# Two-layer decoder with compressed, sliding-window attention, dense and expert feed-forward

A Trainium2 kernel in raw Bass, and a series of changes to it. Each change is traced through the code, then its result is given.

The kernel runs a decoder over 256 tokens as two 128-row tiles, with each engine's program written out by hand and ordered only by semaphores. Weights stream through a seven-slot `ring`; the Tensor engine projects into banks 0 to 3 and turns results through `bank[4]` and `bank[5]`. Even-numbered turns are copied out by the Scalar engine and counted in `moved_a`, odd-numbered ones by the Vector engine and counted in `moved_v`. The expert phase is a runtime loop of 8 or 16 passes: each pass gathers rows, runs seven gate/up steps and the output matmuls, and scatters the previous pass's result. Every buffer reuse in that loop is guarded by a counting semaphore whose target is linear in the pass index `i`.

## The inputs

The reference program's inputs, by name, type and shape:

~~~text
x: float32 [1, 256, 1024]
positions: int32 [1, 256]
w_in_a: float32 [1, 1024, 2608]
w_out_a: float32 [1, 1024, 1024]
cmp_pos: float32 [1, 2, 32, 64]
cmp_w1: float32 [1, 2, 2048, 256]
cmp_w2: float32 [1, 2, 256, 64]
w_kv_shared: float32 [1024, 256]
w_q_b: float32 [1, 1024, 1024]
w_out_b: float32 [1, 1024, 1024]
sinks_b: float32 [1, 16]
ln_g: float32 [2, 2, 1024]
ln_b: float32 [2, 2, 1024]
dense_w_in: float32 [1, 1024, 5632]
dense_w_out: float32 [1, 2816, 1024]
moe_router: float32 [1, 1024, 8]
moe_w_in: float32 [1, 8, 1024, 7168]
moe_w_out: float32 [1, 8, 3584, 1024]
~~~

## The kernel

This version passes the check below. Parts that the changes do not touch are left out, as marked.

~~~python
from contextlib import ExitStack
import concourse.bass as bass
from concourse import mybir
from concourse.bass import ds
F32 = mybir.dt.float32
BF16 = mybir.dt.bfloat16
I32 = mybir.dt.int32
ALU = mybir.AluOpType
ACT = mybir.ActivationFunctionType
X = mybir.AxisListType.X
P = 128
SEQ, D, HD = 256, 1024, 64
NT = SEQ // P
DC = D // P
ROT = HD // 4
ROPE_THETA = 500000.0
A_IN, A_KV = 2608, 256
CMP_STRIDE, CMP_HID = 16, 256
N_CMP = SEQ // CMP_STRIDE - 1
CMP_PAIRS = 16
FF, FFE, NE = 2816, 3584, 8
DENSE_COLS = 256
N_DENSE_IN = FF // DENSE_COLS
N_DENSE_OUT = -(-FF // (4 * P))
FT = FFE // 512
DEPTH = 2
ALPHA = float((2 * DEPTH) ** 0.25)
SCALE = HD ** -0.5
LN_EPS = 1e-5
NEG = -1e30
RING = 7
SLOT = 4096
TWO_PI_PARTS = (6.28125, 1.9350051879882812e-03, 3.0199159819e-07)
# ... lines 34 to 40 left out
ITEMS = weight_items()
N_FIRST = len(ITEMS)
EXPERT = []
# ... lines 44 to 48 left out
PER_EXPERT = len(EXPERT)
# ... lines 50 to 63 left out
JOBS_A = attention_jobs(("cmp", "slc", "win"))
JOBS_B = attention_jobs(("swa",))
PROJ_A = [(k, n, tt, w) for n, (k, w) in enumerate(
    [("cmpkv", 512), ("slckv", 512), ("winkv", 512), ("gate", 48), ("q0", 512), ("q1", 512)]) for tt in range(NT)]
PROJ_B = [(k, n, tt, w) for n, (k, w) in enumerate([("kv", 256), ("qb0", 512), ("qb1", 512)]) for tt in range(NT)]
TURNS = {"cmpkv": 2, "slckv": 1, "winkv": 1, "gate": 0, "q0": 2, "q1": 2, "kv": 1, "qb0": 0, "qb1": 2}
def decoder_kernel(nc, x, positions, w_in_a, w_out_a, cmp_pos, cmp_w1, cmp_w2, w_kv_shared, w_q_b, w_out_b,
                   sinks_b, ln_g, ln_b, dense_w_in, dense_w_out, moe_router, moe_w_in, moe_w_out, out):
    ctx = ExitStack()
    with ctx:
        def sb(name, shape, dt=F32):
            return ctx.enter_context(nc.sbuf_tensor(name, shape, dt))
        def sem(name):
            return ctx.enter_context(nc.semaphore(name))
# ... lines 78 to 158 left out
        bank = [ctx.enter_context(nc.psum_tensor(f"bank{i}", [P, 512], F32)) for i in range(8)]
        landed = [sem(f"landed{i}") for i in range(RING)]
        x_landed = sem("x_landed")
        pos_landed = sem("pos_landed")
        small_landed = sem("small_landed")
        ln_landed = sem("ln_landed")
        consts = sem("consts")
        consts_step = sem("consts_step")
        dve_step = sem("dve_step")
        trig_in = sem("trig_in")
        trig = sem("trig")
        turned = sem("turned")
        moved_a = sem("moved_a")
        moved_v = sem("moved_v")
        post = sem("post")
        projected = sem("projected")
        staged_a = sem("staged_a")
        staged_v = sem("staged_v")
        cmp_built = sem("cmp_built")
        cmp_hid = sem("cmp_hid")
        cmp_act = sem("cmp_act")
        cmp_kv = sem("cmp_kv")
# ... lines 181 to 225 left out
        def slot_of(n):
            return n % RING
        def use_of(n):
            return n // RING + 1
# ... lines 230 to 272 left out
        def weight(kind):
            return 64 if kind in ("out_a", "out_b") else 32
        def landed_value(n):
            return sum(weight(ITEMS[m][0]) for m in range(n + 1) if slot_of(m) == slot_of(n))
        BEFORE = [sum(weight(ITEMS[m][0]) for m in range(N_FIRST) if slot_of(m) == s) for s in range(RING)]
        def expert_slot(k):
            return slot_of(N_FIRST + k)
# ... lines 280 to 283 left out
        AT = {}
        for n, (kind, c) in enumerate(ITEMS):
            AT.setdefault(kind, n)
        def moved(eng, n):
            if n >= 0:
                eng.wait_ge(moved_v if n % 2 else moved_a, n // 2 + 1)
        T_X = 0
        T_A = T_X + 4
        first_a = [T_A + sum(TURNS[p[0]] for p in PROJ_A[:j]) for j in range(len(PROJ_A) + 1)]
        T_HID = first_a[-1]
        T_JA = T_HID + 1
        T_H1 = T_JA + len(JOBS_A)
        T_H2 = T_H1 + 4
        T_B = T_H2 + 4
        first_b = [T_B + sum(TURNS[p[0]] for p in PROJ_B[:j]) for j in range(len(PROJ_B) + 1)]
        T_JB = first_b[-1]
        T_H3 = T_JB + len(JOBS_B)
        T_END = T_H3 + 4
        def item_free(sp, n):
            kind, c = ITEMS[n]
            nth = n - AT[kind]
            if kind == "in_a":
                sp.wait_ge(projected, NT * (nth + 1))
            elif kind in ("kv", "q_b"):
                sp.wait_ge(projected, len(PROJ_A) + NT * (n - AT["kv"] + 1))
            elif kind == "cmp":
                sp.wait_ge(cmp_hid, c + 1)
            elif kind == "out_a":
                sp.wait_ge(mixed, NT * (c + 1))
# ... lines 313 to 320 left out
        def expert_free(sp, i, k):
            kind, f = EXPERT[k]
            if kind == "g":
                sp.wait_ge(e_g, i * FT + f + 1)
            elif kind == "u":
                sp.wait_ge(e_gu, i * FT + f + 1)
            elif f < FT - 1:
                sp.wait_ge(e_o, i * (FT - 1) + f + 1)
            else:
                sp.wait_ge(e_y, i + 1)
        block = ctx.enter_context(nc.Block())
        @block.sync
        def _(sp):
            for n, (kind, c) in enumerate(ITEMS):
                if n >= RING:
                    item_free(sp, n - RING)
                start_item(sp, n, kind, c)
            def expert_item(i, k, expert, peeled=False):
                kind, f = EXPERT[k]
                if k >= RING:
                    expert_free(sp, i, k - RING)
                elif peeled:
                    item_free(sp, N_FIRST + k - RING)
                else:
                    expert_free(sp, i - 1, k - RING + PER_EXPERT)
                s = expert_slot(k)
                if kind == "o":
                    src = e_out[ds(expert, 1), :, 4 * f:4 * f + 4, :].rearrange("e p c n -> (e p) c n")
                    dst = ring[:, s, :].rearrange("p (c n) -> p c n", c=4)
                else:
                    at = (kind == "u") * FFE + 512 * f
                    src = e_in[ds(expert, 1), :, :, at:at + 512].rearrange("e p c n -> (e p) c n")
                    dst = ring[:, s, :].rearrange("p (c n) -> p c n", c=DC)
                sp.dma_start(dst, src).then_inc(landed[s], 16)
            for k in range(PER_EXPERT):
                if k == RING:
                    sp.wait_ge(plan_ready, 1)
                    steps = sp.value_load(turns_i[0:1, 0:1], min_val=NE, max_val=2 * NE)
                expert_item(0, k, 0, True)
            with sp.Fori(1, steps) as i:
                for k in range(PER_EXPERT):
                    expert_item(i, k, i % NE)
            sp.wait_ge(h_ready, 4 * NT)
            sp.dma_start(out[0].rearrange("(t p) d -> p t d", p=P), h[:, :, :]).then_inc(done, 16)
            sp.wait_ge(done, 16)
        @block.gpsimd
        def _(pool):
            n = [0]
            def step(ins):
                n[0] += 1
                ins.then_inc(consts_step, 1)
                pool.wait_ge(consts_step, n[0])
            step(pool.memset(ident[:, :], 0.0))
            step(pool.affine_select(out=ident[:, :], in_=ident[:, :], compare_op=ALU.not_equal, fill=1.0, base=0,
                                    pattern=[[-1, P]], channel_multiplier=1))
            step(pool.tensor_copy(identb[:, :], ident[:, :]))
            for j in range(ROT // 2):
                step(pool.memset(freq[:, j:j + 1], float(ROPE_THETA ** (-2.0 * j / ROT))))
            step(pool.memset(causal[:, :, :], 0.0))
            step(pool.memset(window[:, :, :], 0.0))
            for m in (causal, window):
                step(pool.affine_select(out=m[:, 1, :], in_=m[:, 1, :], compare_op=ALU.is_ge, fill=NEG, base=0,
                                        pattern=[[-1, P]], channel_multiplier=1))
            step(pool.affine_select(out=window[:, 0, :], in_=window[:, 0, :], compare_op=ALU.is_ge, fill=NEG, base=-1,
                                    pattern=[[1, P]], channel_multiplier=-1))
            step(pool.memset(cmpmask[:, :, :, :], NEG))
            for tt in range(NT):
                for g in range(4):
                    part = cmpmask[:, tt, g, 16 * g:16 * g + 16]
                    step(pool.memset(part, 0.0))
                    step(pool.affine_select(out=part, in_=part, compare_op=ALU.is_ge, fill=NEG,
                                            base=P * tt - (2 * CMP_STRIDE - 1), pattern=[[-CMP_STRIDE, 16]],
                                            channel_multiplier=1))
            step(pool.memset(seen[:, :], 1.0))
            step(pool.affine_select(out=seen[:, 0:1], in_=seen[:, 0:1], compare_op=ALU.is_ge, fill=0.0,
                                    base=-(2 * CMP_STRIDE - 1), pattern=[[0, 1]], channel_multiplier=1))
            step(pool.memset(onesb[:, :], 1.0))
            step(pool.affine_select(out=earlier[:, :], in_=onesb[:, :], compare_op=ALU.is_ge, fill=0.0, base=-1,
                                    pattern=[[1, P]], channel_multiplier=-1))
            step(pool.iota(slots[:, :], [[1, P]], base=0, channel_multiplier=0, allow_small_or_imprecise_dtypes=True))
            step(pool.iota(order[:, :, :], [[0, NT], [-1, NE]], base=NE, channel_multiplier=0,
                           allow_small_or_imprecise_dtypes=True))
            step(pool.memset(cmp_in[:, :, :, :], 0.0))
            pool.memset(slotx[:, :, 16:17], -1.0).then_inc(consts, 1)
            pool.memset(gatex[:, :, 16:17], 0.0).then_inc(consts, 1)
        @block.scalar
        def _(act_e):
# ... lines 408 to 426 left out
            def copy_turned(n, dst):
                act_e.wait_ge(turned, n + 1)
                act_e.activation(dst, bank[4 + n % 2][:, :].rearrange("p (c n) -> p c n", c=dst.shape[1])
                                 if len(dst.shape) == 3 else bank[4 + n % 2][:, 0:dst.shape[1]], ACT.Copy)\
                     .then_inc(moved_a, 1)
            def turn_h(first):
                for n in range(first % 2, 4, 2):
                    tt, q = n // 2, n % 2
                    copy_turned(first + n, hT[:, 4 * q:4 * q + 4, tt * P:tt * P + P])
            turn_h(T_X)
            def stage_part(j, proj, base, nturn):
                kind, _, tt, w = proj[j]
                act_e.wait_ge(projected, base + j + 1)
                src = bank[j % 4]
                s = stage[:, j % 2, :]
                if j >= 2:
                    act_e.wait_ge(turned, nturn[j - 1])
                if kind == "cmpkv":
                    act_e.activation(s.rearrange("p (g a d) -> p g a d", g=8, a=2)[:, :, 0, :],
                                     src[:, :].rearrange("p (g d) -> p g d", g=8), ACT.Copy).then_inc(staged_a, 1)
                elif kind in ("slckv", "winkv", "kv"):
                    nk = w // 2
                    v = vw if kind == "winkv" else vs
                    act_e.activation(v[:, tt, 0:nk], src[:, nk:w], ACT.Copy)
                    act_e.activation(s[:, 0:nk].rearrange("p (g d) -> p g d", d=HD)[:, :, ROT:],
                                     src[:, 0:nk].rearrange("p (g d) -> p g d", d=HD)[:, :, ROT:], ACT.Copy)\
                         .then_inc(staged_a, 1)
                elif kind == "gate":
                    act_e.activation(gates[:, tt, :], src[:, 0:48], ACT.Sigmoid).then_inc(staged_a, 1)
                elif kind in ("q0", "q1"):
                    act_e.activation(s[:, 0:512].rearrange("p (r b d) -> p b r d", r=4, b=2),
                                     src[:, :].rearrange("p (b r d) -> p b r d", b=2, r=4), ACT.Copy)\
                         .then_inc(staged_a, 1)
                else:
                    b = int(kind[-1])
                    act_e.activation(s.rearrange("p (r b d) -> p b r d", r=8, b=2)[:, b, :, ROT:],
                                     src[:, :].rearrange("p (r d) -> p r d", r=8)[:, :, ROT:], ACT.Copy)\
                         .then_inc(staged_a, 1)
            def take_turned(j, proj, first):
                for t, n in enumerate(range(first[j], first[j + 1])):
                    if n % 2 == 0:
                        copy_projection(act_e, n, proj[j], t)
            def copy_projection(eng, n, p, t):
# ... lines 470 to 488 left out
                else:
                    act_e.activation(qrT[:, 4 * t:4 * t + 4, cols],
                                     src[:, :].rearrange("p (g n) -> p g n", g=4), ACT.Copy).then_inc(moved_a, 1)
            for j in range(len(PROJ_A) + 1):
                if j < len(PROJ_A):
                    stage_part(j, PROJ_A, 0, first_a)
                if j >= 1:
                    take_turned(j - 1, PROJ_A, first_a)
            act_e.wait_ge(cmp_hid, 2)
            act_e.activation(hid[0:64, :, :].rearrange("p a b -> p (a b)"), bank[6][0:64, :], ACT.Gelu_apprx_tanh)\
                 .then_inc(cmp_act, 1)
            if T_HID % 2 == 0:
                act_e.wait_ge(turned, T_HID + 1)
                for twice in range(2):
                    ins = act_e.activation(hidT.rearrange("p a c n -> p (a c) n")[:, :, 64 * twice:64 * twice + 64],
                                           bank[4][:, 0:256].rearrange("p (g n) -> p g n", g=4), ACT.Copy)
                ins.then_inc(moved_a, 1)
            act_e.wait_ge(cmp_kv, 1)
            act_e.activation(kcT, bank[7][:, 0:P], ACT.Copy).then_inc(kc_ready, 1)
            def attention(jobs, base, first, acc_base, swa):
                accs = acc_base
                for i in range(len(jobs) + 4):
                    if i < len(jobs):
                        _, pb, b, tt, h0, nh, w, _, _ = jobs[i]
                        act_e.wait_ge(shifted, base + i + 1)
                        if i >= 3:
                            act_e.wait_ge(turned, first + i - 2)
                        for k in range(nh):
                            ins = act_e.activation(ex[:, i % 3, k * w:k * w + w], bank[i % 4][:, k * w:k * w + w],
                                                   ACT.Exp, bias=nb[:, i % 4, k:k + 1], scale=SCALE,
                                                   accum_out=sums[:, i % 4, k:k + 1])
                        if swa:
                            ins = act_e.activation(es[:, i % 4, 0:nh], sn[:, i % 4, 0:nh], ACT.Exp)
                        ins.then_inc(expd, 1)
                    if 2 <= i < len(jobs) + 2 and (first + i - 2) % 2 == 0:
                        n = first + i - 2
                        act_e.wait_ge(turned, n + 1)
                        if i >= 4:
                            act_e.wait_ge(summed, base + i - 3)
                        act_e.activation(pT[:, n % 2, :], bank[4 + n % 2][:, :], ACT.Copy).then_inc(moved_a, 1)
                    if i >= 4:
                        _, pb, b, tt, _, _, _, _, closes = jobs[i - 4]
                        if closes:
                            act_e.wait_ge(summed, base + i - 3)
                            act_e.activation(hT[b * 64:b * 64 + 64, 4 * pb:4 * pb + 4, tt * P:tt * P + P],
                                             bank[6 + accs % 2][b * 64:b * 64 + 64, :].rearrange("p (r n) -> p r n", r=4),
                                             ACT.Copy).then_inc(heads_out, 1)
                            accs += 1
# ... lines 537 to 563 left out
            act_e.wait_ge(gap_ready, 1)
            act_e.activation(top[:, 5, :, :], top[:, 4, :, :], ACT.Exp).then_inc(gap_exp, 1)
            def take_rows(value):
                act_e.wait_ge(e_rows, value)
                act_e.activation(xgT[:, 0:4, :], bank[2][:, :].rearrange("p (c n) -> p c n", c=4), ACT.Copy)\
                     .then_inc(e_rows_a, 1)
            act_e.wait_ge(plan_ready, 1)
            steps = act_e.value_load(turns_i[0:1, 0:1], min_val=NE, max_val=2 * NE)
            take_rows(1)
            with act_e.Fori(0, steps) as i:
                for f in range(FT + 1):
                    if f < FT:
                        act_e.wait_ge(e_gu, i * FT + f + 1)
                        act_e.wait_ge(e_act, i * FT + max(f - 1, 0))
                        act_e.activation(esilu[:, f % 2, :], bank[2 * (f % 2)][:, :], ACT.Silu).then_inc(e_silu, 1)
                    if f >= 1 and (f - 1) % 2 == 0:
                        act_e.wait_ge(e_turned, i * FT + f)
                        act_e.activation(eactT[:, 0, :, :], bank[4][:, :].rearrange("p (c n) -> p c n", c=4), ACT.Copy)\
                             .then_inc(e_moved_a, 1)
                take_rows(i + 2)
                act_e.wait_ge(e_y, i + 1)
                act_e.activation(ysb[:, 0:512], bank[6][:, :], ACT.Copy).then_inc(e_y_a, 1)
            for tt in range(NT):
                act_e.wait_ge(var_ready, NT * 3 + tt + 1)
                act_e.activation(std[:, tt, 0:1], std[:, tt, 1:2], ACT.Sqrt).then_inc(std_ready, 1)
        @block.tensor
        def _(pe):
# ... lines 591 to 601 left out
            def turn_h(first):
                for n in range(4):
                    tt, q = n // 2, n % 2
                    turn(first + n, [h[:, tt, (4 * q + c) * P:(4 * q + c + 1) * P] for c in range(4)])
# ... lines 606 to 614 left out
            def project(j, proj, base, stage_item):
# ... lines 616 to 618 left out
                if base + j >= 4:
                    pe.wait_ge(staged_a, base + j - 3)
                    pe.wait_ge(staged_v, base + j - 3)
                wt = item(n, DC, w)
                for c in range(DC):
                    ins = pe.matmul(bank[j % 4][:, 0:w], hT[:, c, tt * P:tt * P + P], wt[:, c, :],
                                    start=(c == 0), stop=(c == DC - 1))
                ins.then_inc(projected, 1)
            def turn_projection(j, proj, base, first):
                kind, _, tt, w = proj[j]
                pe.wait_ge(staged_a, base + j + 1)
                pe.wait_ge(staged_v, base + j + 1)
                s = stage[:, j % 2, :]
                if kind == "cmpkv":
# ... lines 633 to 651 left out
            for kv in range(2):
# ... lines 653 to 655 left out
                for j in range(CMP_PAIRS):
                    ins = pe.matmul(bank[6][0:64, 256 * kv:256 * kv + 256], cmp_in[:, kv, j, :],
                                    item(n, 16, 256)[:, j, :], start=(j == 0), stop=(j == CMP_PAIRS - 1))
                ins.then_inc(cmp_hid, 1)
            pe.wait_ge(cmp_act, 1)
            turn(T_HID, [hid[0:64, kv, c * P:c * P + P] for kv in range(2) for c in range(2)])
# ... lines 662 to 665 left out
            for c in range(2):
                ins = pe.matmul(bank[7][:, P:2 * P], hidT[:, 1, c, :], w2[:, 1, c, :, :].rearrange("p a d -> p (a d)"),
                                start=(c == 0), stop=(c == 1))
            ins.then_inc(cmp_kv, 1)
            def attention(jobs, base, first, acc_base):
                accs = acc_base
                for i in range(len(jobs) + 3):
                    if i < len(jobs):
                        br, pb, b, tt, h0, nh, w, _, _ = jobs[i]
                        if base + i >= 4:
                            pe.wait_ge(expd, base + i - 3)
                        sc = bank[i % 4]
                        if br == "cmp":
                            mask = cmpmask[:, tt, 2 * pb + b, :]
                        else:
                            m = window if br == "swa" else causal
                            mask = m[:, 1, :] if tt == 0 else m[:, :, :].rearrange("p a n -> p (a n)")
                        mask = mask.rearrange("p (a n) -> p a n", a=1).to_broadcast([P, nh, w])
                        pe.matmul(sc[:, :], identb[:, :], mask, start=True, stop=False, skip_group_check=True)
                        q = qT if br == "cmp" else qrT
                        half = slice(64 * b, 64 * b + 64)
                        keys = {"cmp": kcT[half, :], "slc": ksT[half, pb, 0:w], "win": kwT[half, pb, 0:w],
                                "swa": ksT[half, 0, 0:w]}[br]
# ... lines 689 to 725 left out
            def next_h(k, first):
# ... lines 727 to 729 left out
                moved(pe, first + 3)
            pe.wait_ge(kc_ready, 1)
            pe.wait_ge(vc_ready, 1)
            attention(JOBS_A, 0, T_JA, 0)
# ... lines 734 to 781 left out
            pe.matmul(bank[7][:, 2 * NE:3 * NE], onesb[:, :], selb[:, 0, :], start=True, stop=False)
            pe.matmul(bank[7][:, 2 * NE:3 * NE], onesb[:, :], selb[:, 1, :], start=False, stop=True)\
              .then_inc(ranked, 1)
            def gather(value):
                pe.wait_ge(e_pick, value)
                for c in range(DC):
                    for tt in range(NT):
                        ins = pe.matmul(bank[2 + c // 4][:, (c % 4) * P:(c % 4) * P + P], h[:, tt, c * P:c * P + P],
                                        pick[:, tt, :], start=(tt == 0), stop=(tt == NT - 1))
                ins.then_inc(e_rows, 1)
            def scatter(i):
                pe.wait_ge(e_putT_moved, i)
                pe.wait_ge(e_y_a, i - 1)
                pe.wait_ge(e_y_v, i + 1)
                for n in range(4):
                    tt, half = n // 2, n % 2
                    if n >= 2:
                        pe.wait_ge(e_added, 4 * i + n - 4)
                    pe.matmul(bank[4 + n % 2][:, :], putT[:, tt, :], ysb[:, 512 * half:512 * half + 512],
                              start=True, stop=True).then_inc(e_back, 1)
            pe.wait_ge(plan_ready, 1)
            steps = pe.value_load(turns_i[0:1, 0:1], min_val=NE, max_val=2 * NE)
            gather(1)
            with pe.Fori(0, steps) as i:
                for f in range(FT + 2):
                    if f < FT:
                        if f == 0:
                            pe.wait_ge(e_rows_a, i + 1)
                            pe.wait_ge(e_rows_v, i + 1)
                        pe.wait_ge(e_act, i * FT + max(f - 1, 0))
                        for part, kind in enumerate("gu"):
                            k = EXPERT.index((kind, f))
                            s = expert_slot(k)
                            pe.wait_ge(landed[s], expert_landed(i, k))
                            w = ring[:, s, :].rearrange("p (c n) -> p c n", c=DC)
                            for c in range(DC):
                                ins = pe.matmul(bank[2 * (f % 2) + part][:, :], xgT[:, c, :], w[:, c, :],
                                                start=(c == 0), stop=(c == DC - 1))
                            ins.then_inc(e_g if part == 0 else e_gu, 1)
                    if f == 0:
                        scatter(i + 1)
                    if f >= 2:
                        k = EXPERT.index(("o", f - 2))
                        s = expert_slot(k)
                        pe.wait_ge(landed[s], expert_landed(i, k))
                        if f % 2 == 0:
                            pe.wait_ge(e_moved_a, i * ((FT + 1) // 2) + (f - 2) // 2 + 1)
                        else:
                            pe.wait_ge(e_moved_v, i * (FT // 2) + (f - 3) // 2 + 1)
                        w = ring[:, s, :].rearrange("p (c n) -> p c n", c=4)
                        for j in range(4):
                            for half in range(2):
                                ins = pe.matmul(bank[6 + half][:, :], eactT[:, f % 2, j, :],
                                                w[:, j, 512 * half:512 * half + 512],
                                                start=(f == 2 and j == 0), stop=(f == FT + 1 and j == 3))
                        ins.then_inc(e_o if f - 2 < FT - 1 else e_y, 1)
                    if 1 <= f <= FT:
                        pe.wait_ge(e_act, i * FT + f)
                        if f <= 2:
                            pe.wait_ge(e_added, 4 * i + 3 + f)
                        if f == 2:
                            pe.wait_ge(e_putT_moved, i + 1)
                        if f >= 3:
                            if f % 2:
                                pe.wait_ge(e_moved_a, i * ((FT + 1) // 2) + (f - 3) // 2 + 1)
                            else:
                                pe.wait_ge(e_moved_v, i * (FT // 2) + (f - 4) // 2 + 1)
                        for j in range(4):
                            ins = pe.transpose(bank[4 + (f - 1) % 2][:, j * P:j * P + P],
                                               act[:, (f - 1) % 2, j * P:j * P + P], ident[:, :])
                        ins.then_inc(e_turned, 1)
                    if f == FT:
                        pe.wait_ge(e_put, i + 1)
                        pe.wait_ge(e_moved_v, (i + 1) * (FT // 2))
                        for tt in range(NT):
                            ins = pe.transpose(bank[5][:, tt * P:tt * P + P], put[:, tt, :], ident[:, :])
                        ins.then_inc(e_putT, 1)
                        gather(i + 2)
            scatter(steps + 1)
        @block.vector
        def _(dve):
            n_step = [0]
            def step(ins):
                n_step[0] += 1
                ins.then_inc(dve_step, 1)
                dve.wait_ge(dve_step, n_step[0])
# ... lines 868 to 882 left out
            dve.tensor_copy(cc[:, :, 8:16], cc[:, :, 0:8])
            step(dve.tensor_scalar(ss[:, :, 8:16], ss[:, :, 0:8], -1.0, None, ALU.mult))
            dve.wait_ge(post, 1)
            dve.tensor_copy(posT[:, :, :], bank[7][:, 0:32].rearrange("p (v j) -> p v j", v=2))
            dve.wait_ge(small_landed, 16 * 7)
            step(dve.tensor_scalar(nsink[:, :], sink[:, :], -1.0, None, ALU.mult))
            def copy_turned(n, dst):
                dve.wait_ge(turned, n + 1)
                dve.tensor_copy(dst, bank[5][:, :].rearrange("p (c n) -> p c n", c=4)).then_inc(moved_v, 1)
            def turn_h(first):
                for n in range(1 - first % 2, 4, 2):
                    tt, q = n // 2, n % 2
                    copy_turned(first + n, hT[:, 4 * q:4 * q + 4, tt * P:tt * P + P])
            turn_h(T_X)
            def rotate(src, dst, tt, heads):
                wide = [P, heads, ROT]
                c = cc[:, tt, :].rearrange("p (a n) -> p a n", a=1).to_broadcast(wide)
# ... lines 900 to 906 left out
                return v.rearrange("p (b r) d -> p b r d", b=2) if len(dst.shape) == 4 else v
            def rot2_of(dst, heads, at):
                v = rot2[:, 0:heads, at:at + 8]
                return v.rearrange("p (b r) d -> p b r d", b=2) if len(dst.shape) == 4 else v
            def stage_part(j, proj, base, nturn):
                kind, _, tt, w = proj[j]
                if j >= 1:
                    dve.wait_ge(staged_v, base + j)
                dve.wait_ge(staged_a, base + j + 1)
                src = bank[j % 4]
                s = stage[:, j % 2, :]
                if j >= 2:
                    dve.wait_ge(turned, nturn[j - 1])
                if kind == "cmpkv":
                    dve.tensor_copy(s.rearrange("p (g a d) -> p g a d", g=8, a=2)[:, :, 1, :],
                                    src[:, :].rearrange("p (g d) -> p g d", g=8)).then_inc(staged_v, 1)
                elif kind in ("slckv", "winkv", "kv"):
                    nk = w // 2
                    rotate(src[:, 0:nk].rearrange("p (g d) -> p g d", d=HD)[:, :, 0:ROT],
                           s[:, 0:nk].rearrange("p (g d) -> p g d", d=HD)[:, :, 0:ROT], tt, nk // HD)\
                        .then_inc(staged_v, 1)
                elif kind == "gate":
                    dve.tensor_scalar(gates[:, tt, 0:16], gates[:, tt, 0:16], seen[:, tt:tt + 1], None, ALU.mult)\
                       .then_inc(staged_v, 1)
                elif kind in ("q0", "q1"):
                    dst = s[:, 512:1024].rearrange("p (r b d) -> p b r d", r=4, b=2)
                    dve.tensor_copy(dst[:, :, :, ROT:],
                                    src[:, :].rearrange("p (b r d) -> p b r d", b=2, r=4)[:, :, :, ROT:])
                    rotate(src[:, :].rearrange("p (r d) -> p r d", r=8)[:, :, 0:ROT], dst[:, :, :, 0:ROT], tt, 8)\
                        .then_inc(staged_v, 1)
                else:
                    b = int(kind[-1])
                    rotate(src[:, :].rearrange("p (r d) -> p r d", r=8)[:, :, 0:ROT],
                           s.rearrange("p (r b d) -> p b r d", r=8, b=2)[:, b, :, 0:ROT], tt, 8).then_inc(staged_v, 1)
            def take_turned(j, proj, first):
                kind, _, tt, _ = proj[j]
                cols = slice(tt * P, tt * P + P)
                for t, n in enumerate(range(first[j], first[j + 1])):
                    if n % 2 == 0:
                        continue
                    dve.wait_ge(turned, n + 1)
                    src = bank[5]
                    four = src[:, :].rearrange("p (g n) -> p g n", g=4)
                    if kind == "cmpkv":
                        lo = 1 if tt == 0 else 0
                        dve.tensor_copy(kcvT[0:64, t, :, cols], four[0:64])
                        ins = dve.tensor_copy(kcvT[64:128, t, :, tt * P + lo - 1:tt * P + P - 1], four[64:128, :, lo:])
                    elif kind in ("slckv", "winkv"):
                        ins = dve.tensor_copy((ksT if kind == "slckv" else kwT)[:, :, cols],
                                              src[:, 0:256].rearrange("p (g n) -> p g n", g=2))
                    elif kind in ("q0", "q1"):
                        pb = int(kind[-1])
                        ins = dve.tensor_copy((qrT if t else qT)[:, 4 * pb:4 * pb + 4, cols], four)
                    elif kind == "kv":
                        ins = dve.tensor_copy(ksT[:, 0, cols], src[:, 0:P])
                    else:
                        ins = dve.tensor_copy(qrT[:, 4 * t:4 * t + 4, cols], four)
                    ins.then_inc(moved_v, 1)
            for j in range(len(PROJ_A) + 1):
                if j < len(PROJ_A):
                    stage_part(j, PROJ_A, 0, first_a)
                if j >= 1:
                    take_turned(j - 1, PROJ_A, first_a)
            moved(dve, first_a[2] - 1)
            moved(dve, first_a[2] - 2)
            for kv in range(2):
                for g in range(4):
                    by_row = kcvT[:, kv, g, :].rearrange("p (n s two) -> p s n two", s=8, two=2)[:, :, :, 0]
                    for upper in range(2):
                        n0 = upper
                        pos = posT[:, kv, 8 * upper:8 * upper + 8].rearrange("p (j n) -> p j n", n=1)\
                            .to_broadcast([P, 8, N_CMP])
# ... lines 979 to 981 left out
            if T_HID % 2:
                dve.wait_ge(turned, T_HID + 1)
                for twice in range(2):
                    ins = dve.tensor_copy(hidT.rearrange("p a c n -> p (a c) n")[:, :, 64 * twice:64 * twice + 64],
                                          bank[5][:, 0:256].rearrange("p (g n) -> p g n", g=4))
                ins.then_inc(moved_v, 1)
            dve.wait_ge(kc_ready, 1)
            dve.tensor_copy(vc, bank[7][:, P:2 * P]).then_inc(vc_ready, 1)
            def attention(jobs, base, first, swa):
                for i in range(len(jobs) + 3):
                    if i < len(jobs):
                        br, pb, b, tt, h0, nh, w, _, _ = jobs[i]
                        dve.wait_ge(scored, base + i + 1)
                        step(dve.tensor_reduce(mx[:, i % 4, 0:nh], bank[i % 4][:, :].rearrange("p (k n) -> p k n", k=nh),
                                               X, ALU.max))
                        if swa:
                            h_at = 8 * b + 4 * pb + h0
                            step(dve.scalar_tensor_tensor(out=nb[:, i % 4, 0:nh], in0=mx[:, i % 4, 0:nh], scalar=-SCALE,
                                                          in1=nsink[:, h_at:h_at + nh], op0=ALU.mult, op1=ALU.min))
                            dve.tensor_tensor(sn[:, i % 4, 0:nh], sink[:, h_at:h_at + nh], nb[:, i % 4, 0:nh], ALU.add)\
                               .then_inc(shifted, 1)
                        else:
                            dve.tensor_scalar(nb[:, i % 4, 0:nh], mx[:, i % 4, 0:nh], -SCALE, None, ALU.mult)\
                               .then_inc(shifted, 1)
                    if 1 <= i <= len(jobs):
                        br, pb, b, tt, h0, nh, w, _, _ = jobs[i - 1]
                        m = (i - 1) % 4
                        dve.wait_ge(expd, base + i)
                        if swa:
                            step(dve.tensor_tensor(sums[:, m, 0:nh], sums[:, m, 0:nh], es[:, m, 0:nh], ALU.add))
                        step(dve.reciprocal(rg[:, m, 0:nh], sums[:, m, 0:nh]))
                        if not swa:
                            g_at = 16 * ("cmp", "slc", "win").index(br) + 4 * (2 * pb + b) + h0
                            step(dve.tensor_tensor(rg[:, m, 0:nh], rg[:, m, 0:nh], gates[:, tt, g_at:g_at + nh], ALU.mult))
                        e = ex[:, (i - 1) % 3, :].rearrange("p (k n) -> p k n", k=nh)
                        dve.tensor_tensor(e, e, rg[:, m, 0:nh].rearrange("p (k n) -> p k n", n=1).to_broadcast([P, nh, w]),
                                          ALU.mult).then_inc(normed, 1)
                    if 2 <= i < len(jobs) + 2 and (first + i - 2) % 2:
                        n = first + i - 2
                        dve.wait_ge(turned, n + 1)
                        if i >= 4:
                            dve.wait_ge(summed, base + i - 3)
                        dve.tensor_copy(pT[:, 1, :], bank[5][:, :]).then_inc(moved_v, 1)
            def norm(k, ready):
                dve.wait_ge(ln_landed, 32 * (k + 1))
                for tt in range(NT):
                    dve.bn_stats(stats[:, tt, 0, :], pre[:, tt, 0:512])
                    step(dve.bn_stats(stats[:, tt, 1, :], pre[:, tt, 512:1024]))
                    step(dve.bn_aggr(mv[:, tt, :], stats[:, tt, :, :].rearrange("p a b -> p (a b)")))
                    dve.tensor_scalar(std[:, tt, 1:2], mv[:, tt, 1:2], LN_EPS, None, ALU.add).then_inc(var_ready, 1)
                for tt in range(NT):
                    dve.wait_ge(std_ready, NT * k + tt + 1)
# ... lines 1034 to 1065 left out
            turn_h(T_H3)
            dve.tensor_scalar(pre[:, :, :], h[:, :, :], ALPHA, None, ALU.mult).then_inc(e_added, 1)
            logits, best, pick1, rest, pick2, sel, gw, tmp = (lg[:, k, :, :] for k in range(8))
            wide = [P, NT, NE]
# ... lines 1070 to 1093 left out
            dve.wait_ge(ranked, 1)
            step(dve.tensor_scalar(tmp, bank[7][:, 0:NT * NE].rearrange("p (t e) -> p t e", t=NT), 1.0, None, ALU.add))
            step(dve.tensor_tensor(tmp, tmp, sel, ALU.mult))
            dve.tensor_scalar(slotx[:, :, 0:NE], tmp, -1.0, None, ALU.add)
            step(dve.tensor_scalar(slotx[:, :, NE:2 * NE], tmp, -1.0 - P, None, ALU.add))
            step(dve.tensor_reduce(cnt[:, 0:1], bank[7][:, 2 * NE:3 * NE], X, ALU.max))
            step(dve.tensor_scalar(cnt[:, 1:2], cnt[:, 0:1], float(P), None, ALU.is_gt))
            dve.tensor_scalar(turns_i[:, :], cnt[:, 1:2], float(NE), float(NE), ALU.mult, ALU.add)\
               .then_inc(plan_ready, 1)
            def build_pick(at, value):
                dve.wait_ge(e_rows, value)
                for tt in range(NT):
                    ins = dve.tensor_scalar(pick[:, tt, :], slots[:, :], slotx[:, tt, at], None, ALU.is_equal)
                ins.then_inc(e_pick, 1)
            def take_rows(value):
                dve.wait_ge(e_rows, value)
                dve.tensor_copy(xgT[:, 4:8, :], bank[3][:, :].rearrange("p (c n) -> p c n", c=4)).then_inc(e_rows_v, 1)
            def add_back(i):
                dve.wait_ge(e_added, 4 * i - 3)
                for n in range(4):
                    tt, half = n // 2, n % 2
                    dve.wait_ge(e_back, 4 * i + n - 3)
                    cols = slice(512 * half, 512 * half + 512)
                    dve.tensor_tensor(pre[:, tt, cols], pre[:, tt, cols], bank[4 + n % 2][:, :], ALU.add)\
                       .then_inc(e_added, 1)
            dve.wait_ge(e_added, 1)
            dve.memset(ysb[:, 0:512], 0.0).then_inc(e_y_v, 1)
            dve.memset(ysb[:, 512:1024], 0.0).then_inc(e_y_v, 1)
            dve.memset(putT, 0.0).then_inc(e_putT_moved, 1)
            dve.wait_ge(plan_ready, 1)
            steps = dve.value_load(turns_i[0:1, 0:1], min_val=NE, max_val=2 * NE)
            build_pick(slice(0, 1), 0)
            take_rows(1)
            with dve.Fori(0, steps) as i:
                for f in range(FT + 1):
                    if f < FT:
                        dve.wait_ge(e_silu, i * FT + f + 1)
                        dve.wait_ge(e_turned, i * FT + max(f - 1, 0))
                        dve.tensor_tensor(act[:, f % 2, :], esilu[:, f % 2, :], bank[2 * (f % 2) + 1][:, :], ALU.mult)\
                           .then_inc(e_act, 1)
                    if f == 0:
                        add_back(i + 1)
                    if f == 3:
                        build_pick(ds(i + 1, 1), i + 1)
                        dve.wait_ge(e_putT, i)
                        for tt in range(NT):
                            ins = dve.tensor_scalar(put[:, tt, :], slots[:, :], slotx[:, tt, ds(i, 1)],
                                                    gatex[:, tt, ds(i, 1)], ALU.is_equal, ALU.mult)
                        ins.then_inc(e_put, 1)
                    if f >= 1 and (f - 1) % 2:
                        dve.wait_ge(e_turned, i * FT + f)
                        dve.tensor_copy(eactT[:, 1, :, :], bank[5][:, :].rearrange("p (c n) -> p c n", c=4))\
                           .then_inc(e_moved_v, 1)
                dve.wait_ge(e_putT, i + 1)
                dve.tensor_copy(putT, bank[5][:, 0:2 * P].rearrange("p (t n) -> p t n", t=NT)).then_inc(e_putT_moved, 1)
                take_rows(i + 2)
                dve.wait_ge(e_y, i + 1)
                dve.tensor_copy(ysb[:, 512:1024], bank[7][:, :]).then_inc(e_y_v, 1)
            add_back(steps + 1)
            dve.wait_ge(e_added, 4 * steps + 5)
            norm(3, 0)
_INS = ['x', 'positions', 'w_in_a', 'w_out_a', 'cmp_pos', 'cmp_w1', 'cmp_w2', 'w_kv_shared', 'w_q_b', 'w_out_b',
        'sinks_b', 'ln_g', 'ln_b', 'dense_w_in', 'dense_w_out', 'moe_router', 'moe_w_in', 'moe_w_out']
def kernel(**inputs):
# ... lines 1158 to 1163 left out
    for name in _INS:
        a = _np.ascontiguousarray(inputs[name])
        arrays[f"in_{name}_dram"] = a
        args.append(nc.dram_tensor(f"in_{name}_dram", a.shape, _mybir.dt.from_np(a.dtype), kind="ExternalInput").ap())
    args.append(nc.dram_tensor("out_0_dram", (1, SEQ, D), F32, kind="ExternalOutput").ap())
# ... lines 1169 to 1172 left out
~~~

## The check

Each version is built for the chip and then run in the instruction-level simulator with its race detector on. The run must end, and the outputs must be finite and agree with the reference within bounds. A version can fail by a data race (a PSUM bank conflict among them), a semaphore race, a deadlock, NaN or inf, wrong values, a read of memory that it has not written, or a refusal by the build. The simulator fills memory that was never written with NaN and refuses most reads of bytes that still belong to an earlier tile.

## Change 1, to the kernel above

~~~diff
--- before.py
+++ after.py
@@ -820,6 +820,8 @@
                             ins.then_inc(e_g if part == 0 else e_gu, 1)
                     if f == 0:
                         scatter(i + 1)
+                    if f == FT:
+                        gather(i + 2)
                     if f >= 2:
                         k = EXPERT.index(("o", f - 2))
                         s = expert_slot(k)
@@ -838,7 +840,7 @@
                     if 1 <= f <= FT:
                         pe.wait_ge(e_act, i * FT + f)
                         if f <= 2:
-                            pe.wait_ge(e_added, 4 * i + 3 + f)
+                            pe.wait_ge(e_added, 4 * i + 4)
                         if f == 2:
                             pe.wait_ge(e_putT_moved, i + 1)
                         if f >= 3:
@@ -856,7 +858,6 @@
                         for tt in range(NT):
                             ins = pe.transpose(bank[5][:, tt * P:tt * P + P], put[:, tt, :], ident[:, :])
                         ins.then_inc(e_putT, 1)
-                        gather(i + 2)
             scatter(steps + 1)
         @block.vector
         def _(dve):
~~~

The change issues `gather(i + 2)` at the start of the `f == FT` work instead of its end, and makes the `e_added` wait `4 * i + 4` for both early transposes. Two things are to be checked: whether banks 2 and 3 have been fully read before `gather` writes them, and whether `add_back` has finished reading `bank[5]` before the `f == 2` transposes write it.

`FT` is 7 and step `f` fills `bank[2 * (f % 2) + part]`, so banks 2 and 3 are last filled at `f` = 5. The Vector multiply of that step waits for the Silu that read bank 2, reads bank 3 itself, and raises `e_act` to 7i+6. At `f` = 6 the Tensor engine waits for exactly that value before its transposes, so the gather at `f` = 7 follows both reads. `take_rows` rewrites `xgT` only after `e_rows`. Matmuls complete in program order, so the `f` = 6 matmuls that read `xgT` are done by then.

`e_added` is 4i+1 when pass `i` starts, and `add_back(i + 1)` raises it to 4i+5. The value 4i+4 covers the third addition, on `bank[4]`, which is what `f` = 1 needs. The fourth reads `bank[5]`. Before the `f` = 2 transposes the Tensor engine also waits for `e_act` at 7i+2, the multiply of `f` = 1. That multiply stands behind all four additions on the Vector engine. `e_act` is raised when that multiply completes, and the Vector engine's queue is strict FIFO, so the additions ahead of it are complete and `bank[5]` has been read.

Verdict: it passes the check.

Result: the version passed the check.

## Change 2, to the kernel above

This one passes the check and is taken as given; a later change starts from it.

~~~diff
--- before.py
+++ after.py
@@ -1101,7 +1101,8 @@
             dve.tensor_scalar(turns_i[:, :], cnt[:, 1:2], float(NE), float(NE), ALU.mult, ALU.add)\
                .then_inc(plan_ready, 1)
             def build_pick(at, value):
-                dve.wait_ge(e_rows, value)
+                if value is not None:
+                    dve.wait_ge(e_rows, value)
                 for tt in range(NT):
                     ins = dve.tensor_scalar(pick[:, tt, :], slots[:, :], slotx[:, tt, at], None, ALU.is_equal)
                 ins.then_inc(e_pick, 1)
~~~

## Change 3, on top of change 1

~~~diff
--- before.py
+++ after.py
@@ -430,7 +430,7 @@
                                  if len(dst.shape) == 3 else bank[4 + n % 2][:, 0:dst.shape[1]], ACT.Copy)\
                      .then_inc(moved_a, 1)
             def turn_h(first):
-                for n in range(first % 2, 4, 2):
+                for n in range(0, 4, 2):
                     tt, q = n // 2, n % 2
                     copy_turned(first + n, hT[:, 4 * q:4 * q + 4, tt * P:tt * P + P])
             turn_h(T_X)
@@ -494,7 +494,7 @@
                     stage_part(j, PROJ_A, 0, first_a)
                 if j >= 1:
                     take_turned(j - 1, PROJ_A, first_a)
-            act_e.wait_ge(cmp_hid, 2)
+            act_e.wait_ge(cmp_hid, 1)
             act_e.activation(hid[0:64, :, :].rearrange("p a b -> p (a b)"), bank[6][0:64, :], ACT.Gelu_apprx_tanh)\
                  .then_inc(cmp_act, 1)
             if T_HID % 2 == 0:
@@ -513,6 +513,8 @@
                         act_e.wait_ge(shifted, base + i + 1)
                         if i >= 3:
                             act_e.wait_ge(turned, first + i - 2)
+                        elif i == 0:
+                            moved(act_e, first - 1)
                         for k in range(nh):
                             ins = act_e.activation(ex[:, i % 3, k * w:k * w + w], bank[i % 4][:, k * w:k * w + w],
                                                    ACT.Exp, bias=nb[:, i % 4, k:k + 1], scale=SCALE,
@@ -674,6 +676,9 @@
                         br, pb, b, tt, h0, nh, w, _, _ = jobs[i]
                         if base + i >= 4:
                             pe.wait_ge(expd, base + i - 3)
+                        else:
+                            pe.wait_ge(staged_a, len(PROJ_A))
+                            pe.wait_ge(staged_v, len(PROJ_A))
                         sc = bank[i % 4]
                         if br == "cmp":
                             mask = cmpmask[:, tt, 2 * pb + b, :]
@@ -791,12 +796,12 @@
                 ins.then_inc(e_rows, 1)
             def scatter(i):
                 pe.wait_ge(e_putT_moved, i)
-                pe.wait_ge(e_y_a, i - 1)
-                pe.wait_ge(e_y_v, i + 1)
+                pe.wait_ge(e_y_a, i)
+                pe.wait_ge(e_y_v, i)
                 for n in range(4):
                     tt, half = n // 2, n % 2
                     if n >= 2:
-                        pe.wait_ge(e_added, 4 * i + n - 4)
+                        pe.wait_ge(e_added, 4 * i + n - 2 - 3)
                     pe.matmul(bank[4 + n % 2][:, :], putT[:, tt, :], ysb[:, 512 * half:512 * half + 512],
                               start=True, stop=True).then_inc(e_back, 1)
             pe.wait_ge(plan_ready, 1)
@@ -891,7 +896,7 @@
                 dve.wait_ge(turned, n + 1)
                 dve.tensor_copy(dst, bank[5][:, :].rearrange("p (c n) -> p c n", c=4)).then_inc(moved_v, 1)
             def turn_h(first):
-                for n in range(1 - first % 2, 4, 2):
+                for n in range(1, 4, 2):
                     tt, q = n // 2, n % 2
                     copy_turned(first + n, hT[:, 4 * q:4 * q + 4, tt * P:tt * P + P])
             turn_h(T_X)
@@ -911,9 +916,7 @@
                 return v.rearrange("p (b r) d -> p b r d", b=2) if len(dst.shape) == 4 else v
             def stage_part(j, proj, base, nturn):
                 kind, _, tt, w = proj[j]
-                if j >= 1:
-                    dve.wait_ge(staged_v, base + j)
-                dve.wait_ge(staged_a, base + j + 1)
+                dve.wait_ge(projected, base + j + 1)
                 src = bank[j % 4]
                 s = stage[:, j % 2, :]
                 if j >= 2:
@@ -927,6 +930,7 @@
                            s[:, 0:nk].rearrange("p (g d) -> p g d", d=HD)[:, :, 0:ROT], tt, nk // HD)\
                         .then_inc(staged_v, 1)
                 elif kind == "gate":
+                    dve.wait_ge(staged_a, base + j + 1)
                     dve.tensor_scalar(gates[:, tt, 0:16], gates[:, tt, 0:16], seen[:, tt:tt + 1], None, ALU.mult)\
                        .then_inc(staged_v, 1)
                 elif kind in ("q0", "q1"):
@@ -970,6 +974,7 @@
                     take_turned(j - 1, PROJ_A, first_a)
             moved(dve, first_a[2] - 1)
             moved(dve, first_a[2] - 2)
+            step(dve.tensor_copy(top[:, 0, :, :], top[:, 0, :, :])) if False else None
             for kv in range(2):
                 for g in range(4):
                     by_row = kcvT[:, kv, g, :].rearrange("p (n s two) -> p s n two", s=8, two=2)[:, :, :, 0]
@@ -986,7 +991,7 @@
                     ins = dve.tensor_copy(hidT.rearrange("p a c n -> p (a c) n")[:, :, 64 * twice:64 * twice + 64],
                                           bank[5][:, 0:256].rearrange("p (g n) -> p g n", g=4))
                 ins.then_inc(moved_v, 1)
-            dve.wait_ge(kc_ready, 1)
+            dve.wait_ge(cmp_kv, 1)
             dve.tensor_copy(vc, bank[7][:, P:2 * P]).then_inc(vc_ready, 1)
             def attention(jobs, base, first, swa):
                 for i in range(len(jobs) + 3):
@@ -1110,7 +1115,6 @@
                 dve.wait_ge(e_rows, value)
                 dve.tensor_copy(xgT[:, 4:8, :], bank[3][:, :].rearrange("p (c n) -> p c n", c=4)).then_inc(e_rows_v, 1)
             def add_back(i):
-                dve.wait_ge(e_added, 4 * i - 3)
                 for n in range(4):
                     tt, half = n // 2, n % 2
                     dve.wait_ge(e_back, 4 * i + n - 3)
~~~

The change alters waits in the projection, compression, attention and expert phases, fixes the `turn_h` loop starts, and drops a wait from `add_back`. Two things are to be checked: whether both halves of `bank[6]` are complete when `cmp_hid` reaches 1 and the Gelu reads them, and whether the `e_y_a` count that `scatter(1)` awaits can be reached before the first pass ends.

Each `kv` round writes 256 columns of `bank[6]` and adds 1 to `cmp_hid`, so at 1 the Gelu reads 512 columns of which half may be unfinished. `e_y_a` rises only in the Scalar copy that waits for `e_y`, and `e_y` rises only after the "o" matmuls that the Tensor engine issues behind `scatter(1)`. That scatter now waits for `e_y_a` at 1, a circle that cannot open. Both are faults, and both lie after the projections of `PROJ_A`.

In `stage_part` the Vector engine used to wait for `staged_a` at `base + j + 1`, which the Scalar engine's copy raises on completion. The new line is `dve.wait_ge(projected, base + j + 1)`. At `j` = 0 both engines therefore wait for `projected` at 1 alone, since the `turned` wait starts at `j` = 2. The kind is "cmpkv", so both read all 512 columns of `bank[0]` on 128 partitions.

Their writes into `stage` are disjoint (`a` = 0 and `a` = 1), but their reads share a PSUM bank and all four quadrants with no order between them. The first projection already races.

Verdict: it fails with a data race.

Result: the version failed with a data race.

~~~text
PsumBankConflict: PSUM bank conflict (core 0): Activation READ(bank0) and the earlier DVE READ(bank0) both use PSUM bank 0, partitions 0-31, and nothing orders them: the earlier instruction is DVE instruction #19 and engine Activation is only synchronized with DVE instructions through #18. Two engines may not access one 2048-byte PSUM bank within the same 32-partition quadrant at the same time, reads included and whether or not their bytes overlap (here partitions 0-127 on DVE and 0-127 on Activation): the bank is one single-ported RAM per partition and the hardware does not arbitrate. On trn2 the NEFF runs to completion and NRT reports TRAINIUM_NC_ERROR_TYPE_PSUM_COLLISION (NRT_EXEC_COMPLETED_WITH_ERR, code 1004), a colliding read can return corrupted data and a colliding Activation or DVE write is mostly dropped; measured for every pairing of a PE write, an Activation read or write and a DVE read or write in one block, clean across quadrants and across banks. Order the two with a semaphore wait, or put them on different banks. (neuron-cc's scheduler fences such pairs, in a pass concourse does not run; Tile serializes the accesses to each PSUM bank.)
[cut]
~~~

## Change 4, to the kernel above

~~~diff
--- before.py
+++ after.py
@@ -430,7 +430,7 @@
                                  if len(dst.shape) == 3 else bank[4 + n % 2][:, 0:dst.shape[1]], ACT.Copy)\
                      .then_inc(moved_a, 1)
             def turn_h(first):
-                for n in range(first % 2, 4, 2):
+                for n in range(0, 4, 2):
                     tt, q = n // 2, n % 2
                     copy_turned(first + n, hT[:, 4 * q:4 * q + 4, tt * P:tt * P + P])
             turn_h(T_X)
@@ -890,7 +890,7 @@
                 dve.wait_ge(turned, n + 1)
                 dve.tensor_copy(dst, bank[5][:, :].rearrange("p (c n) -> p c n", c=4)).then_inc(moved_v, 1)
             def turn_h(first):
-                for n in range(1 - first % 2, 4, 2):
+                for n in range(1, 4, 2):
                     tt, q = n // 2, n % 2
                     copy_turned(first + n, hT[:, 4 * q:4 * q + 4, tt * P:tt * P + P])
             turn_h(T_X)
~~~

The change gives the Scalar engine's `turn_h` the local indices 0 and 2, and the Vector engine's 1 and 3, whatever the parity of `first`. Two things are to be checked: whether the Vector engine's `copy_turned` reads the bank that turn `first + n` wrote, and whether `moved_a` and `moved_v` still mean what `moved` assumes for each turn.

The 16 turns of `PROJ_A` put `T_JA` at 21. A job fills 512 columns, so each of the four groups needs two "cmp" jobs and three each for "slc" and "win", 32 in all, and `T_H1` is 53. The Scalar engine's `copy_turned` names the bank of a turn as `bank[4 + n % 2]`: turn 53 is in `bank[5]`, turn 54 in `bank[4]`. The Vector engine's `copy_turned` always reads `bank[5]`. With local index 1 it now handles turn 54, waits for `turned` at 55, and reads `bank[5]`, which holds turn 53.

The Scalar engine reads `bank[5]` for turn 53 after `turned` reaches 54. Turn 54 needs only `bank[4]` free, so `turned` at 55 says nothing about that read. Two engines' unordered reads share one bank and its quadrants, a collision. The quarter stored in `hT` is also the wrong one.

For turn 53 `moved` awaits `moved_v` at 27. The Scalar copy of that turn now raises `moved_a`, and `moved_v` reaches 27 through the misdirected copy. That false permission takes effect only after the Vector engine's misdirected read.

Verdict: it fails with a data race.

Result: the version failed with a data race.

~~~text
PsumBankConflict: PSUM bank conflict (core 0): DVE READ(bank5) and the earlier Activation READ(bank5) both use PSUM bank 5, partitions 0-31, and nothing orders them: the earlier instruction is Activation instruction #170 and engine DVE is only synchronized with Activation instructions through #167. Two engines may not access one 2048-byte PSUM bank within the same 32-partition quadrant at the same time, reads included and whether or not their bytes overlap (here partitions 0-127 on Activation and 0-127 on DVE): the bank is one single-ported RAM per partition and the hardware does not arbitrate. On trn2 the NEFF runs to completion and NRT reports TRAINIUM_NC_ERROR_TYPE_PSUM_COLLISION (NRT_EXEC_COMPLETED_WITH_ERR, code 1004), a colliding read can return corrupted data and a colliding Activation or DVE write is mostly dropped; measured for every pairing of a PE write, an Activation read or write and a DVE read or write in one block, clean across quadrants and across banks. Order the two with a semaphore wait, or put them on different banks. (neuron-cc's scheduler fences such pairs, in a pass concourse does not run; Tile serializes the accesses to each PSUM bank.)
[cut]
~~~

## Change 5, on top of change 2

~~~diff
--- before.py
+++ after.py
@@ -569,15 +569,16 @@
                      .then_inc(e_rows_a, 1)
             act_e.wait_ge(plan_ready, 1)
             steps = act_e.value_load(turns_i[0:1, 0:1], min_val=NE, max_val=2 * NE)
+            act_e.memzero(ysb[:, 0:512]).then_inc(e_y_a, 1)
             take_rows(1)
             with act_e.Fori(0, steps) as i:
                 for f in range(FT + 1):
                     if f < FT:
                         act_e.wait_ge(e_gu, i * FT + f + 1)
-                        act_e.wait_ge(e_act, i * FT + max(f - 1, 0))
+                        act_e.wait_ge(e_act, i * FT + max(f - 1, 0) + 1)
                         act_e.activation(esilu[:, f % 2, :], bank[2 * (f % 2)][:, :], ACT.Silu).then_inc(e_silu, 1)
                     if f >= 1 and (f - 1) % 2 == 0:
-                        act_e.wait_ge(e_turned, i * FT + f)
+                        act_e.wait_ge(e_turned, i * FT + f + 1)
                         act_e.activation(eactT[:, 0, :, :], bank[4][:, :].rearrange("p (c n) -> p c n", c=4), ACT.Copy)\
                              .then_inc(e_moved_a, 1)
                 take_rows(i + 2)
@@ -791,8 +792,8 @@
                 ins.then_inc(e_rows, 1)
             def scatter(i):
                 pe.wait_ge(e_putT_moved, i)
-                pe.wait_ge(e_y_a, i - 1)
-                pe.wait_ge(e_y_v, i + 1)
+                pe.wait_ge(e_y_a, i)
+                pe.wait_ge(e_y_v, i)
                 for n in range(4):
                     tt, half = n // 2, n % 2
                     if n >= 2:
@@ -801,6 +802,8 @@
                               start=True, stop=True).then_inc(e_back, 1)
             pe.wait_ge(plan_ready, 1)
             steps = pe.value_load(turns_i[0:1, 0:1], min_val=NE, max_val=2 * NE)
+            pe.sem_inc(e_turned, 1)
+            pe.sem_inc(e_putT, 1)
             gather(1)
             with pe.Fori(0, steps) as i:
                 for f in range(FT + 2):
@@ -808,7 +811,7 @@
                         if f == 0:
                             pe.wait_ge(e_rows_a, i + 1)
                             pe.wait_ge(e_rows_v, i + 1)
-                        pe.wait_ge(e_act, i * FT + max(f - 1, 0))
+                        pe.wait_ge(e_act, i * FT + max(f - 1, 0) + 1)
                         for part, kind in enumerate("gu"):
                             k = EXPERT.index((kind, f))
                             s = expert_slot(k)
@@ -836,7 +839,7 @@
                                                 start=(f == 2 and j == 0), stop=(f == FT + 1 and j == 3))
                         ins.then_inc(e_o if f - 2 < FT - 1 else e_y, 1)
                     if 1 <= f <= FT:
-                        pe.wait_ge(e_act, i * FT + f)
+                        pe.wait_ge(e_act, i * FT + f + 1)
                         if f <= 2:
                             pe.wait_ge(e_added, 4 * i + 3 + f)
                         if f == 2:
@@ -1118,34 +1121,34 @@
                     dve.tensor_tensor(pre[:, tt, cols], pre[:, tt, cols], bank[4 + n % 2][:, :], ALU.add)\
                        .then_inc(e_added, 1)
             dve.wait_ge(e_added, 1)
-            dve.memset(ysb[:, 0:512], 0.0).then_inc(e_y_v, 1)
             dve.memset(ysb[:, 512:1024], 0.0).then_inc(e_y_v, 1)
             dve.memset(putT, 0.0).then_inc(e_putT_moved, 1)
+            dve.sem_inc(e_act, 1)
             dve.wait_ge(plan_ready, 1)
             steps = dve.value_load(turns_i[0:1, 0:1], min_val=NE, max_val=2 * NE)
-            build_pick(slice(0, 1), 0)
+            build_pick(slice(0, 1), None)
             take_rows(1)
             with dve.Fori(0, steps) as i:
                 for f in range(FT + 1):
                     if f < FT:
                         dve.wait_ge(e_silu, i * FT + f + 1)
-                        dve.wait_ge(e_turned, i * FT + max(f - 1, 0))
+                        dve.wait_ge(e_turned, i * FT + max(f - 1, 0) + 1)
                         dve.tensor_tensor(act[:, f % 2, :], esilu[:, f % 2, :], bank[2 * (f % 2) + 1][:, :], ALU.mult)\
                            .then_inc(e_act, 1)
                     if f == 0:
                         add_back(i + 1)
                     if f == 3:
                         build_pick(ds(i + 1, 1), i + 1)
-                        dve.wait_ge(e_putT, i)
+                        dve.wait_ge(e_putT, i + 1)
                         for tt in range(NT):
                             ins = dve.tensor_scalar(put[:, tt, :], slots[:, :], slotx[:, tt, ds(i, 1)],
                                                     gatex[:, tt, ds(i, 1)], ALU.is_equal, ALU.mult)
                         ins.then_inc(e_put, 1)
                     if f >= 1 and (f - 1) % 2:
-                        dve.wait_ge(e_turned, i * FT + f)
+                        dve.wait_ge(e_turned, i * FT + f + 1)
                         dve.tensor_copy(eactT[:, 1, :, :], bank[5][:, :].rearrange("p (c n) -> p c n", c=4))\
                            .then_inc(e_moved_v, 1)
-                dve.wait_ge(e_putT, i + 1)
+                dve.wait_ge(e_putT, i + 2)
                 dve.tensor_copy(putT, bank[5][:, 0:2 * P].rearrange("p (t n) -> p t n", t=NT)).then_inc(e_putT_moved, 1)
                 take_rows(i + 2)
                 dve.wait_ge(e_y, i + 1)
~~~

The change primes `e_act`, `e_turned` and `e_putT` with one increment, raises their waits by one, and zeroes the first half of `ysb` on the Scalar engine. Two things are to be checked: whether each raised wait stands for the same completed work as before, and whether `scatter`'s new `e_y_a` and `e_y_v` waits cover both halves of `ysb` on every pass.

`dve.sem_inc(e_act, 1)`, `pe.sem_inc(e_turned, 1)` and `pe.sem_inc(e_putT, 1)` each run once before the loop, so every later count is one higher. The diff raises all three `e_act` waits (one Scalar, two Tensor), all three `e_turned` waits (one Scalar, two Vector) and both `e_putT` waits by 1. For instance `e_act` at `i * FT + f + 1` is one prime plus 7i+f multiplies, the same multiplies that `i * FT + f` stood for. The wait dropped by `build_pick(slice(0, 1), None)` was for `e_rows` at 0, which always holds.

The first half of `ysb` is now zeroed only by the Scalar engine, since the Vector `memset` of it is gone. `e_y_a` starts at 1 from `memzero` and `e_y_v` at 1 from the `memset` of the second half. In pass `i`, `scatter(i + 1)` awaits i+1 on both, which is the zeroing plus `i` copies of each half. `scatter(1)` thus finds two zeroed halves, and the final `scatter(steps + 1)` finds all `steps` copies complete.

Verdict: it passes the check.

Result: the version passed the check.

## Change 6, on top of change 5

~~~diff
--- before.py
+++ after.py
@@ -1132,7 +1132,7 @@
                 for f in range(FT + 1):
                     if f < FT:
                         dve.wait_ge(e_silu, i * FT + f + 1)
-                        dve.wait_ge(e_turned, i * FT + max(f - 1, 0) + 1)
+                        dve.wait_ge(e_turned, i * FT + max(f - 1, 0))
                         dve.tensor_tensor(act[:, f % 2, :], esilu[:, f % 2, :], bank[2 * (f % 2) + 1][:, :], ALU.mult)\
                            .then_inc(e_act, 1)
                     if f == 0:
~~~

The change lowers by one the `e_turned` wait before the Vector engine's multiply into `act`, while `e_turned` stays primed. Two things are to be checked: whether the transposes reading `act[:, f % 2, :]` are complete, by this wait or through `e_silu`, before the multiply overwrites it, and whether the same holds at the start of a pass for the previous pass's last transposes.

The multiply of step `f` rewrites `act[:, f % 2, :]`, which the multiply of `f` - 2 filled and the transposes of Tensor step `f` - 1 read. With the prime included, the lowered wait proves one transpose group fewer, through step `f` - 2 only. The multiply also waits for `e_silu` at 7i+f+1, and that Silu waits for `e_gu` at 7i+f+1, raised by the last "u" matmul of Tensor step `f`. This matmul is issued after the step `f` - 1 transposes. The Trainium skill's page "TensorE: Matmul & The Clock Gate" states that matmuls start and complete in program order, and a transpose is a matmul. The reads are therefore finished.

At the start of pass `i`, step 0 rewrites the half that Tensor step 7 of the previous pass transposed, and step 1 the half transposed in step 6. `e_silu` at 7i+1 rests on `e_gu` at 7i+1, a matmul issued after the whole previous pass, so both transpose groups are complete. In pass 0 steps 0 and 1 meet no earlier transposes of the loop, and the wait for `e_turned` at 0 passes.

Verdict: it passes the check.

Result: the version passed the check.

## Change 7, to the kernel above

~~~diff
--- before.py
+++ after.py
@@ -569,6 +569,7 @@
                      .then_inc(e_rows_a, 1)
             act_e.wait_ge(plan_ready, 1)
             steps = act_e.value_load(turns_i[0:1, 0:1], min_val=NE, max_val=2 * NE)
+            act_e.memzero(ysb[:, 0:512]).then_inc(e_y_a, 1)
             take_rows(1)
             with act_e.Fori(0, steps) as i:
                 for f in range(FT + 1):
~~~

The change adds a Scalar engine `memzero` of `ysb[:, 0:512]` that increments `e_y_a` before the expert loop. Two things are to be checked: whether this write is ordered against the Vector engine's `memset` of the same half of `ysb`, and whether `scatter`'s wait for `e_y_a` at `i - 1` still implies that the preceding pass's copy from `bank[6]` is complete.

On the Vector engine `plan_ready` is raised by the `turns_i` instruction, and only afterwards does `dve.memset(ysb[:, 0:512], 0.0)` run, raising `e_y_v`. The Scalar engine waits for `plan_ready` at 1, loads `steps`, and then runs `memzero` on the same `ysb[:, 0:512]`. It never waits for `e_y_v`; only `scatter` does. The count it waited for precedes the `memset`, so two engines access one half of `ysb` with no order between them, and the race detector refuses the pair. Both store zeros, so this pair alone would leave the same bytes on a chip.

`scatter(i + 1)` awaits `e_y_a` at `i`, which stood for `i` copies out of `bank[6]`. With `memzero` counted, it stands for i-1 copies. In pass 1, `scatter(2)` is let through by the zeroing alone, while `e_y_v` at 3 covers just the second half. It can read `ysb[:, 0:512]` before the copy of pass 0 lands. That fault can harm values on a chip too, but it needs a second pass, and the unordered zeroing stands before the loop.

Verdict: it fails with a data race.

Result: the version failed with a data race.

~~~text
RaceCondition: Single-core race (core 0)
READ(arena) without proper synchronization with prior op WRITE(arena) which is DVE instruction #474, but this READ is only synchronized with DVE instructions through #473.
Prior Instruction I-4018 : DVE Memset wait:S[e_added]>=1 out=[dt.float32@arena_set+4096:[[12544, 128], [1, 512]]] mode=Const constant=0  update:S[e_y_v]++1
Current Instruction I-969 : ACT Activation out=[dt.uint32@arena_set+4096:[[12544, 128], [1, 512]]] in=[dt.uint32@arena_set+4096:[[12544, 128], [1, 512]], 0, 0, 0] func=ActivationFunctionType.Identity  update:S[e_y_a]++1
~~~
